# A change to a kernel

A Trainium2 kernel in raw Bass. Each change is traced through the code before it is run; then its result is given, and at the end why.

## The inputs

From the reference program:

~~~python
D_MODEL = 1024
BATCH = 1
SEQ = 2048
DEPTH = 1
MIX_W = 256
N_BRANCH = 4
CONV_A = 3
SC_HEADS = 4
POOL_WINDOWS = (2, 4, 8, 16)
POOL_GROUPS = len(POOL_WINDOWS)
POOL_GC = MIX_W // POOL_GROUPS
S5_GROUP_CH = 16
S5_GROUPS = MIX_W // S5_GROUP_CH
S5_STATE = 64
S5_EIG_CLIP = -1e-4
LRU_HEADS = 4
LRU_HD = MIX_W // LRU_HEADS
LRU_CONV = 4
LRU_C = 8.0
COLS_A = 3 * MIX_W
COLS_B = MIX_W
COLS_C = MIX_W
COLS_D = 2 * MIX_W
IN_COLS = COLS_A + COLS_B + COLS_C + COLS_D
N_GROUPS = 4
EXP_PER_GROUP = 8
N_EXPERTS = N_GROUPS * EXP_PER_GROUP
TOP_K = 2
D_EXPERT = 512
MOE_BLOCK = 128
EPS = 1e-6
kernel_name = "hybrid_gated_conv_pool_s5_rglru_hmoe"
~~~

The reference program's inputs, by name, type and shape:

~~~text
x: float32 [1, 2048, 1024]
norm1_g: float32 [1, 1024]
w_in: float32 [1, 1024, 1792]
conv_a_w: float32 [1, 3, 256]
pool_w: float32 [1, 4, 64, 64]
pool_b: float32 [1, 4, 64]
pool_scale: float32 [1, 256]
s5_lambda_re: float32 [1, 16, 64]
s5_lambda_im: float32 [1, 16, 64]
s5_log_step: float32 [1, 16]
s5_b_re: float32 [1, 16, 64, 16]
s5_b_im: float32 [1, 16, 64, 16]
s5_c_re: float32 [1, 16, 16, 64]
s5_c_im: float32 [1, 16, 16, 64]
s5_d: float32 [1, 256]
s5_glu_w: float32 [1, 256, 256]
s5_glu_b: float32 [1, 256]
lru_conv_w: float32 [1, 4, 256]
lru_conv_b: float32 [1, 256]
lru_wa: float32 [1, 4, 64, 64]
lru_ba: float32 [1, 4, 64]
lru_wx: float32 [1, 4, 64, 64]
lru_bx: float32 [1, 4, 64]
lru_lambda: float32 [1, 256]
merge_gate_w: float32 [1, 1024, 4096]
merge_gate_b: float32 [1, 4096]
branch_w: float32 [1, 4, 256, 1024]
w_out: float32 [1, 1024, 1024]
norm2_g: float32 [1, 1024]
router_group_w: float32 [1, 1024, 4]
router_group_b: float32 [1, 4]
router_expert_w: float32 [1, 1024, 32]
router_expert_b: float32 [1, 32]
expert_w1: float32 [1, 32, 1024, 512]
expert_w3: float32 [1, 32, 1024, 512]
expert_w2: float32 [1, 32, 512, 1024]
final_norm_g: float32 [1024]
~~~

## The kernel

This version passes the check below. Parts that the changes do not touch are left out, as marked.

~~~python
import math
from contextlib import ExitStack
import concourse.bass as bass
from concourse import mybir
F32 = mybir.dt.float32
F32R = mybir.dt.float32r
I32 = mybir.dt.int32
U32 = mybir.dt.uint32
ALU = mybir.AluOpType
ACT = mybir.ActivationFunctionType
AX = mybir.AxisListType
ds = bass.ds
P = 128
T = 2048
D = 1024
KD = D // P
# ... lines 17 to 19 left out
NBR = 4
G, EPG = 4, 8
E = G * EPG
DE = 512
FE = DE // P
R = G + E
HB = P // 2
PARTS = 5
BOTH, HIGH, LOW = slice(0, P), slice(HB, HB + P), slice(HB + P, HB + 2 * P)
NSTEP = (T - P) // HB
NB = 94
# ... lines 31 to 34 left out
class Ring:
# ... lines 36 to 39 left out
    def bank(self, use):
# ... lines 41 to 43 left out
class Steps:
    def __init__(self, eng, sem, per=0):
        self.eng, self.sem, self.per, self.n, self.base = eng, sem, per, 0, 0
# ... lines 47 to 51 left out
    def settle(self):
        self.eng.wait_ge(self.sem, self.base + self.n)
# ... lines 54 to 76 left out
def mix_branches(nc, io, dram, held_sems):
    CT = 512
    CH = T // CT
# ... lines 80 to 85 left out
    with ExitStack() as ctx:
        def sb(name, shape, dt=F32):
            return ctx.enter_context(nc.sbuf_tensor(name, shape, dt))
        def sem(name):
            held_sems.append(nc.alloc_semaphore(name))
            return held_sems[-1]
        ps = [ctx.enter_context(nc.psum_tensor(f"mixps{i}", [P, CT], F32)) for i in range(8)]
# ... lines 93 to 102 left out
        gr = Ring(sem("act_tile_full"), sem("act_tile_free"), ps[0:2], g_uses)
        br = Ring(sem("dve_tile_full"), sem("dve_tile_free"), ps[2:4], b_uses)
# ... lines 105 to 108 left out
        ident = sb("ident", [P, P])
# ... lines 110 to 133 left out
        xT = sb("xT", [P, KD, CT])
# ... lines 135 to 167 left out
        y_full, y_free, y_pre, y_sq, y_u, y_t, yg_full, glu_t = (sem("y_full"), sem("y_free"), sem("y_pre"), sem("y_sq"),
# ... lines 169 to 214 left out
        def _(sp):
# ... lines 216 to 219 left out
            def load_x(first):
                for t in range(TC):
                    sp.dma_start(xin[:, t], io["x"][0, ds(first + t * P, P), :]).then_inc(x_in[t], 16)
            def store_xT(first):
                sp.dma_start(dram["xT"][:, :, ds(first, CT)].rearrange("k p t -> p k t"), xT[:]).then_inc(xT_out, 16)
# ... lines 225 to 228 left out
            sp.dma_start(g1[:], io["norm1_g"][0].rearrange("(k p) -> p k", p=P), allow_slow_non_contiguous=True).then_inc(g1_in, 16)
            for dst, src in angle_params:
                sp.dma_start(dst, src, allow_slow_non_contiguous=True).then_inc(angle_in, 16)
            for i in range(len(FIRST_F)):
                load_win(i)
            for dst, src in params:
                sp.dma_start(dst, src, allow_slow_non_contiguous=True).then_inc(par_in, 16)
            sp.wait_ge(bd_zero, 1)
            for i, nm in enumerate(("pool_w", "lru_wa", "lru_wx")):
                for g in range(4):
                    q = 64 * (g % 2)
                    sp.dma_start(bd[q:q + 64, i, g // 2, q:q + 64], io[nm][0, g]).then_inc(bd_in, 16)
# ... lines 241 to 249 left out
            def trip(c, last):
                gb, bb = held(sp, c * GPER + PRE), held(sp, c * BPER)
                c8 = held(sp, c * 8)
                ahead, nxt = held(sp, ((c + 2) % CH) * CT), held(sp, c * CT + CT)
# ... lines 254 to 270 left out
                for i, b in enumerate((1, 3, 0, 2)):
                    sp.wait_ge(ys_full, c8 + 2 * i + 2)
                    sp.sem_inc(passed, 1)
                    sp.dma_start(dram["ys"][b, :, :, ds(c * CT, CT)].rearrange("j p t -> p j t"), ys[:, b]).then_inc(ys_out[b], 16)
# ... lines 275 to 283 left out
        def _(pool):
            pool.memset(bd[:], 0.0).then_inc(bd_zero, 1)
            pool.memset(ident[:], 0.0).then_inc(idz, 1)
# ... lines 287 to 308 left out
        def _(act):
# ... lines 310 to 315 left out
            def scale_rows(c):
                act.wait_ge(rst_set, c + 1)
                for t in range(TC):
                    act.activation(xin[:, t], xin[:, t], ACT.Copy, scale=rst[:, t:t + 1]).then_inc(xh_full, 1)
            def copy_xT(c, base):
                act.wait_ge(xT_out, c * 16 + 16)
                for k in range(KD):
                    act.wait_ge(gr.full, base + k + 1)
                    act.activation(xT[:, k], gr.bank(("t", k))[:], ACT.Copy, scale=g1[:, k:k + 1]).then_inc(gr.free, 1)
            def evac_first(c):
                for f in FIRST_F:
                    act.wait_ge(gr.full, first_turn(c, f))
                    act.activation(DST[f], gr.bank(("f", f))[:], ACT.Copy).then_inc(gr.free, 1)
# ... lines 329 to 338 left out
            for i in range(2):
                for u in range(2):
                    act.activation(BT[i][:, u], ps[4 + i][:, u * P:(u + 1) * P], ACT.Copy).then_inc(pre_a, 1)
                    act.activation(CTr[i][:, u], ps[6 + i][:, u * P:(u + 1) * P], ACT.Copy,
                                   scale=(1.0 if i == 0 else -1.0)).then_inc(pre_a, 1)
            def trip(c, last):
                gb, c8 = held(act, c * GPER + PRE), held(act, c * 8)
                def evac(dst, f):
                    act.wait_ge(gr.full, gb + gr.turn(("f", f)))
                    act.activation(dst, gr.bank(("f", f))[:], ACT.Copy).then_inc(gr.free, 1)
                for n, f in enumerate(SLOT_F):
                    if f in (4, 5):
                        continue
                    if f in (12, 13):
                        act.wait_ge(gr.full, gb + gr.turn(("f", f)))
                        act.activation(lq[:, f - 12], gr.bank(("f", f))[:], ACT.Square).then_inc(lru_a, 1)
# ... lines 355 to 368 left out
                    if n == 5:
                        for j in range(2):
                            act.wait_ge(gl_u, c * 2 + j + 1)
                            act.activation(lq[:, j], lq[:, j], ACT.Tanh, scale=GELU_S).then_inc(gl_t, 1)
                    if n == 7:
                        for j in range(2):
                            act.wait_ge(lru_q, c * 2 + j + 1)
                            act.activation(lru[:, j, 3], lru[:, j, 3], ACT.Sqrt, scale=-0.25).then_inc(lru_m, 1)
# ... lines 377 to 385 left out
                for j in range(2):
                    act.wait_ge(y_u, c * 2 + j + 1)
                    act.activation(yq[:, j], yq[:, j], ACT.Tanh, scale=GELU_S).then_inc(y_t, 1)
# ... lines 389 to 402 left out
        def _(pe):
# ... lines 404 to 411 left out
            def turn_x(c, base):
                pe.wait_ge(xh_full, c * TC + TC)
                for k in range(KD):
                    pe.wait_ge(gr.free, base + k + 1)
                    for t in range(TC):
                        last = pe.transpose(gr.bank(("t", k))[:, t * P:(t + 1) * P], xin[:, t, k * P:(k + 1) * P], ident[:])
                    last.then_inc(gr.full, 1)
# ... lines 419 to 434 left out
            def trip(c, last_trip):
                gb, bb, sb_ = held(pe, c * GPER + PRE), held(pe, c * BPER), held(pe, c * NS)
                pe.wait_ge(gr.free, first_turn(c, 9) + 2)
                for n, f in enumerate(SLOT_F):
# ... lines 439 to 447 left out
                    if n == 3:
                        for j in range(2):
                            pe.wait_ge(xc_full, c * 2 + j + 1)
                            for i, nm in enumerate(("r", "i")):
                                pe.wait_ge(gr.free, gb + gr.turn((nm, j)))
                                pe.matmul(gr.bank((nm, j))[:], bd[:, 1 + i, j], xc[:, j], start=True, stop=True).then_inc(gr.full, 1)
                    if n == 7:
                        for j in range(2):
                            pe.wait_ge(pooled, c * 2 + j + 1)
                            pe.wait_ge(br.free, bb + br.turn(("pool", j)))
                            pe.matmul(br.bank(("pool", j))[:], bd[:, 0, j], ys[:, 1, j], start=True, stop=True).then_inc(br.full, 1)
                    if 2 <= n < NS + 2:
                        s = n - 2
                        u, q = s // 4, 32 * (s % 4)
                        if s % 4 == 0:
                            pe.wait_ge(y_free, c * 2 + u + 1)
# ... lines 464 to 481 left out
        def _(dve):
# ... lines 483 to 486 left out
            dve.sem_inc(y_free, 1)
# ... lines 488 to 535 left out
            dve.tensor_copy(tcos[:, :, 0:1], pt(CO).unsqueeze(2)).then_inc(unit_rot, 1)
            dve.tensor_copy(tsin[:, :, 0:1], pt(ST).unsqueeze(2)).then_inc(unit_rot, 1)
# ... lines 538 to 600 left out
            def trip(c, last):
# ... lines 602 to 684 left out
                def conv_a(j):
                    stood(2 + j)
                    dve.wait_ge(br.full, bb + br.turn(("f", 4 + j)))
                    dve.tensor_tensor(va[:, j, 2:2 + CT], br.bank(("f", 4 + j))[:], bgcg[:, 2 + j], ALU.mult).then_inc(br.free, 1)
# ... lines 689 to 698 left out
                def y_in(u):
                    dve.wait_ge(y_full, cs + 4 * u + 4)
                    dve.scalar_tensor_tensor(yg[:, u], su[:, u], vec[:, SD, u:u + 1], yps[:], ALU.mult, ALU.add).then_inc(y_free, 1)
                    dve.wait_ge(y_free, c2 + u + 2)
# ... lines 703 to 743 left out
            with dve.Fori(0, CH - 1) as c:
                trip(c, False)
            trip(CH - 1, True)
def merge_branches(nc, io, dram, logits, done_sems):
    TM = 512
    TRIPS = T // TM
# ... lines 750 to 755 left out
    PIECE = 4
    PIECES = (KD + 2 * NBR) // PIECE
    SU = NBR
    assert PIECES == MT == 4
    with ExitStack() as ctx:
        def sb(name, shape, dt=F32):
            return ctx.enter_context(nc.sbuf_tensor(name, shape, dt))
        def sem(name):
            return ctx.enter_context(nc.semaphore(name))
        ps = [ctx.enter_context(nc.psum_tensor(f"mrgps{i}", [P, 512], F32)) for i in range(5)]
        act_hi, act_lo = sb("act_hi", [P, KD + 2 * NBR, TM], F32R), sb("act_lo", [P, KD + 2 * NBR, TM], F32R)
        act_raw = sb("act_raw", [P, 2, PIECE * TM])
        merged = sb("merged", [P, KD, TM])
        wout = sb("wout", [P, KD, D])
        w_raw = sb("w_raw", [P, NBR, WK, P])
        w_hi, w_lo = sb("w_hi", [P, 2, WK, P], F32R), sb("w_lo", [P, 2, WK, P], F32R)
        gt, tmp = sb("gt", [P, TM]), sb("tmp", [P, TM])
        xr, xn = sb("xr", [P, 2, D]), sb("xn", [P, 2, D])
        xnT = sb("xnT", [P, KD, P])
        sqj = sb("sqj", [P, D])
        g2 = sb("g2", [P, D])
        rw = sb("rw", [P, KD, R])
        rb = sb("rb", [P, R])
# ... lines 779 to 784 stand in the diff
        r_full, r_free = sem("router_full"), sem("router_free")
        par_in, idz, idn = sem("m_params_in"), sem("m_ident_zero"), sem("m_ident")
        w_in, w_hi_set, w_split = [sem(f"mw_in{k}") for k in range(NBR)], sem("w_hi_set"), sem("w_split")
        act_in, act_hi_set, act_split = [sem(f"acts_in{i}") for i in range(2)], sem("act_hi_set"), sem("act_split")
        wout_in = sem("wout_in")
        x_in, h_out, n_out = ([sem(f"{n}{i}") for i in range(2)] for n in ("xr_in", "h_out", "n_out"))
        h_done, sq_done, n_full = sem("h_done"), sem("h_squared"), sem("xn_full")
        half_b, dstep, passed = sem("half_bias"), sem("m_dve_step"), sem("m_passed")
        nc.clear_and_free_semaphores(done_sems)
        block = ctx.enter_context(nc.Block())
        params = ((mb[:], io["merge_gate_b"][0].rearrange("(k d p) -> p k d", k=NBR, p=P)),
                  (g2[:], io["norm2_g"][0:1].partition_broadcast(P)),
                  (rw[:, :, 0:G], io["router_group_w"][0].rearrange("(k p) n -> p k n", p=P)),
                  (rw[:, :, G:R], io["router_expert_w"][0].rearrange("(k p) n -> p k n", p=P)),
                  (rb[:, 0:G], io["router_group_b"][0:1].partition_broadcast(P)),
                  (rb[:, G:R], io["router_expert_b"][0:1].partition_broadcast(P)))
        @block.sync
        def _(sp):
            def load_piece(m, c):
                cols = ds(m * TM, TM)
                if c < PIECES // 2:
                    src = dram["xT"][PIECE * c:PIECE * (c + 1), :, cols].rearrange("k p t -> p k t")
                else:
                    b = 2 * (c - PIECES // 2)
                    src = dram["ys"][b:b + 2, :, :, cols].rearrange("b j p t -> p (b j) t")
                sp.dma_start(act_raw[:, c % 2].rearrange("p (k t) -> p k t", t=TM), src).then_inc(act_in[c % 2], 16)
            def load_weights(k, d):
                sp.dma_start(w_raw[:, k, 0:KD], io["merge_gate_w"][0, :, ds(k * D + d * P, P)].rearrange("(k p) n -> p k n", p=P))\
                  .then_inc(w_in[k], 16)
                sp.dma_start(w_raw[:, k, KD:WK], io["branch_w"][0, k, :, ds(d * P, P)].rearrange("(k p) n -> p k n", p=P))\
# ... lines 815 to 823 left out
            for dst, src in params:
                sp.dma_start(dst, src, allow_slow_non_contiguous=True).then_inc(par_in, 16)
            sp.dma_start(wout[:], io["w_out"][0].rearrange("(k p) n -> p k n", p=P)).then_inc(wout_in, 16)
# ... lines 827 to 829 left out
            with sp.Fori(0, TRIPS) as m:
                with sp.Fori(0, KD) as d:
                    for k in range(NBR):
                        sp.wait_ge(w_split, (m * KD + d) * SU + (k + 1))
                        load_weights(k, (d + 1) % KD)
                m8 = sp.snap(m * MT)
                def load_x(t):
                    sp.wait_ge(h_out[t % 2], 16 * (MT // 2) * m + 16 * (t // 2) + 16)
                    sp.dma_start(xr[:, t % 2], io["x"][0, ds(m * TM + t * P, P), :]).then_inc(x_in[t % 2], 16)
                load_x(0)
                load_x(1)
                for c in range(2):
                    sp.wait_ge(act_split, m * PIECES + (PIECES + c - 1))
                    load_piece((m + 1) % TRIPS, c)
                for t in range(MT):
                    if t + 2 < PIECES:
                        sp.wait_ge(act_split, m * PIECES + (PIECES + t + 1))
                        load_piece((m + 1) % TRIPS, t + 2)
                    sp.wait_ge(h_done, m8 + t + 1)
                    sp.dma_start(dram["h"][ds(m * TM + t * P, P), :], xr[:, t % 2]).then_inc(h_out[t % 2], 16)
                    sp.wait_ge(n_full, m8 + t + 1)
                    sp.dma_start(dram["xn"][ds(m * TM + t * P, P), :], xn[:, t % 2]).then_inc(n_out[t % 2], 16)
                    if t + 2 < MT:
                        load_x(t + 2)
            for i in range(2):
                sp.wait_ge(h_out[i], 16 + 16 * TRIPS * MT // 2)
                sp.wait_ge(n_out[i], 16 + 16 * TRIPS * MT // 2)
            for k in range(NBR):
                sp.wait_ge(w_in[k], 32 * (1 + TRIPS * KD))
        @block.gpsimd
        def _(pool):
            pool.memset(ident[:], 0.0).then_inc(idz, 1)
# ... lines 862 to 867 stand in the diff
            def piece_high(n, c):
                act.wait_ge(act_in[c % 2], n * 16)
                act.sem_inc(passed, 1)
                act.activation(act_hi[:, PIECE * c:PIECE * (c + 1)].rearrange("p k t -> p (k t)"), act_raw[:, c % 2],
                               ACT.Copy).then_inc(act_hi_set, 1)
            def weights_high(n, k):
                act.wait_ge(w_in[k], n * 32)
                act.sem_inc(passed, 1)
                act.activation(w_hi[:, k % 2].rearrange("p k n -> p (k n)"), w_raw[:, k].rearrange("p k n -> p (k n)"),
                               ACT.Copy).then_inc(w_hi_set, 1)
            piece_high(1, 0)
            weights_high(1, 0)
# ... lines 880 to 882 left out
            with act.Fori(0, TRIPS) as m:
                with act.Fori(0, KD) as d:
                    gb = act.snap(m * GPER + d * SU)
                    md = act.snap(m * KD + d)
                    for k in range(NBR):
# ... lines 888 to 891 left out
                        act.activation(gt[:], gbank[k % 2][:], ACT.Tanh, scale=0.5, bias=mb[:, k, ds(d, 1)]).then_inc(g_free, 1)
                gb = act.snap(m * GPER + KD * SU)
# ... lines 894 to 898 left out
                def turn(t):
                    act.wait_ge(r_full, m8 + t + 1)
                    for h in range(2):
                        act.wait_ge(g_full, gb + 2 * t + h + 1)
                        act.activation(xnT[:, 4 * h:4 * h + 4, :].rearrange("p k t -> p (k t)"), gbank[h][:],
                                       ACT.Copy).then_inc(g_free, 1)
# ... lines 905 to 913 left out
        def _(pe):
            pe.sem_inc(r_full, 1)
            pe.wait_ge(idn, 1)
            with pe.Fori(0, TRIPS) as m:
                with pe.Fori(0, KD) as d:
                    base = pe.snap(m * GPER + d * SU)
                    first = pe.snap((m * KD + d) * SU)
                    pieces = pe.snap(m * PIECES + 1)
                    def product(bank, k, w_tiles, a_tile):
                        for kk in w_tiles:
# ... lines 924 to 926 left out
                            for w, x in ((w_hi, act_hi), (w_hi, act_lo), (w_lo, act_hi)):
                                last = pe.matmul(bank[:], w[:, k % 2, kk], x[:, a], start=(kk == w_tiles[0] and x is act_hi and w is w_hi),
                                                 stop=(kk == w_tiles[-1] and w is w_lo))
                        return last
                    for k in range(NBR):
                        pe.wait_ge(w_split, first + k + 1)
                        pe.wait_ge(g_free, base + k + 1)
                        product(gbank[k % 2], k, range(KD), 0).then_inc(g_full, 1)
# ... lines 935 to 973 left out
        def _(dve):
# ... lines 975 to 977 left out
            def piece_low(n, c):
                dve.wait_ge(act_hi_set, n)
                hi = act_hi[:, PIECE * c:PIECE * (c + 1)].rearrange("p k t -> p (k t)")
                dve.tensor_tensor(act_lo[:, PIECE * c:PIECE * (c + 1)].rearrange("p k t -> p (k t)"), act_raw[:, c % 2],
                                  hi.bitcast(F32), ALU.subtract).then_inc(act_split, 1)
            def weights_low(n, k):
                dve.wait_ge(w_hi_set, n)
                hi, lo = (w[:, k % 2].rearrange("p k n -> p (k n)") for w in (w_hi, w_lo))
                dve.tensor_tensor(lo, w_raw[:, k].rearrange("p k n -> p (k n)"), hi.bitcast(F32), ALU.subtract).then_inc(w_split, 1)
# ... lines 987 to 993 left out
            with dve.Fori(0, TRIPS) as m:
# ... lines 995 to 1030 left out
                def logit(t):
                    dve.wait_ge(r_full, m8 + t + 2)
                    dve.tensor_tensor(logits[:, ds(m8 + t, 1), :].rearrange("p a r -> p (a r)"), rps[:, 0:R], rb[:], ALU.add).then_inc(r_free, 1)
# ... lines 1034 to 1046 left out
def route(nc, logits, table, pos, wts, ends, wt):
    with ExitStack() as ctx:
        def sb(name, shape, dt=F32):
            return ctx.enter_context(nc.sbuf_tensor(name, shape, dt))
        def sem(name):
            return ctx.enter_context(nc.semaphore(name))
# ... lines 1053 to 1078 left out
        def _(pool):
            kw = dict(allow_small_or_imprecise_dtypes=True)
            pool.iota(io_g[:], [[1, G]], base=0, channel_multiplier=0, **kw).then_inc(consts, 1)
            pool.iota(io_e[:], [[1, E]], base=0, channel_multiplier=0, **kw).then_inc(consts, 1)
# ... lines 1083 to 1085 left out
            pool.iota(io_over[:], [[HB, NSTEP]], base=P, channel_multiplier=0, **kw).then_inc(consts, 1)
# ... lines 1087 to 1120 left out
        def _(dve):
# ... lines 1122 to 1140 left out
            for g in range(G):
                s.mark(TTc(em[:, :, EPG * g:EPG * (g + 1)], lgE[:, :, EPG * g:EPG * (g + 1)],
                           gd[:, :, g:g + 1].to_broadcast([P, TT, EPG]), ALU.add))
            s.settle()
            s.link(dve.tensor_reduce(m1[:], em[:], AX.X, ALU.max))
            first_hot(oh[0][:], em[:], m1[:], io_e[:], E, eq[:], ei[:, :, 0])
# ... lines 1147 to 1149 left out
            first_hot(oh[1][:], em[:], m2[:], io_e[:], E, eq[:], ei[:, :, 1])
# ... lines 1151 to 1163 left out
            s.link(TTc(big[:], cnt[:].unsqueeze(2).to_broadcast([P, E, NSTEP]), io_over[:].unsqueeze(1).to_broadcast([P, E, NSTEP]), ALU.is_gt))
# ... lines 1165 to 1168 left out
            s.mark(dve.memset(ends[:, 0:1], 0))
            s.mark(dve.tensor_copy(ends[:, 1:E + 1], nbi[:]))
            s.link(dve.tensor_scalar(nbe[:], nbi[:], -1.0, float(RANKS), ALU.add, ALU.mult))
            s.link(TTc(off[:].rearrange("p t e -> p (t e)"), rank_ps[:], cum[:].rearrange("p t e -> p (t e)"), ALU.add))
            s.link(TTc(off[:], off[:], row(nbe[:], E), ALU.add))
# ... lines 1174 to 1178 left out
            s.mark(dve.tensor_scalar(posq[:], pos[:], HB.bit_length() - 1, RANKS // HB - 1, ALU.logical_shift_right, ALU.bitwise_and))
# ... lines 1180 to 1186 left out
            s.link(dve.scalar_tensor_tensor(slotf[:], backm[:], -float(HB), slotf[:], ALU.mult, ALU.add))
            s.link(TTc(ei[:], ei[:], blkf[:], ALU.add))
            s.link(dve.scalar_tensor_tensor(posf[:], ei[:], float(HB), slotf[:], ALU.mult, ALU.add))
# ... lines 1190 to 1194 left out
                dve.sem_inc(uv_ready, 1)
            dve.wait_ge(tab_ready, 1)
            s.link(dve.tensor_copy(table[:], tab_ps[:, 0:NBT]))
class ExpertWeights:
    def __init__(self, ctx, nc, io):
        def sb(name, shape, dt):
            return ctx.enter_context(nc.sbuf_tensor(name, shape, dt))
        def sem(name):
            return ctx.enter_context(nc.semaphore(name))
        self.io = io
        self.raw13, self.hi13, self.lo13 = (sb(f"w13_{n}", [P, 4, KD * P * 2], dt) for n, dt in (("raw", F32), ("hi", F32R), ("lo", F32R)))
        self.raw2, self.hi2, self.lo2 = (sb(f"w2_{n}", [P, FE, D], dt) for n, dt in (("raw", F32), ("hi", F32R), ("lo", F32R)))
        self.in13, self.in2 = [sem(f"w13_in{i}") for i in range(4)], sem("w2_in")
# ... lines 1208 to 1216 stand in the diff
        act.wait_ge(self.in13[i], e * 16 + 16)
        act.activation(self.hi13[:, i], self.raw13[:, i], ACT.Copy).then_inc(self.high13, 1)
    def write_high2(self, act, e):
        act.wait_ge(self.in2, e * 16 + 16)
        for f in range(FE):
            act.activation(self.hi2[:, f], self.raw2[:, f], ACT.Copy).then_inc(self.high2, 1)
    def write_low13(self, eng, e, i):
        eng.wait_ge(self.high13, e * 4 + (i + 1))
        eng.tensor_tensor(self.lo13[:, i], self.raw13[:, i], self.hi13[:, i].bitcast(F32), ALU.subtract).then_inc(self.split13, 1)
    def write_low2(self, eng, e):
        for f in range(FE):
            eng.wait_ge(self.high2, e * 4 + (f + 1))
            eng.tensor_tensor(self.lo2[:, f], self.raw2[:, f], self.hi2[:, f].bitcast(F32), ALU.subtract).then_inc(self.split2, 1)
def run_experts(nc, dram, table, ends, wt):
    HC = 256
    with ExitStack() as ctx:
        def sb(name, shape, dt=F32):
            return ctx.enter_context(nc.sbuf_tensor(name, shape, dt))
# ... lines 1235 to 1251 stand in the diff
        h_turned, h_high, h_split = sem("h_turned"), sem("h_high"), sem("h_split")
        y_ps, y_free, y_out = sem("y_psum"), sem("y_read"), [sem(f"y_out{i}") for i in range(2)]
        high_set, sum_set, y_high_set, x_both = sem("h_high_set"), sem("h_sum_set"), sem("y_high_set"), sem("x_both")
        passed = sem("x_passed")
        block = ctx.enter_context(nc.Block())
        def over_blocks(eng, half_block, block_of):
            def expert(e, split):
                b0 = eng.value_load(ends[0:1, ds(e, 1)], min_val=0, max_val=NB - 1)
                b1 = eng.value_load(ends[0:1, ds(e + 1, 1)], min_val=1, max_val=NB - 1)
                last = eng.snap(b1 - 1)
                with eng.If(b0 < last):
                    with eng.Fori(b0, last) as g:
                        half_block(g, e)
                block_of(last, e, split)
            with eng.Fori(0, E - 1) as e:
                expert(e, True)
# ... lines 1268 to 1289 stand in the diff
                pool.wait_ge(turned, g * 2 + 2)
                pool.sem_inc(passed, 1)
                pool.tensor_copy(idx[:], table[:, ds(g, 1)]).then_inc(idx_set, 1)
                pool.wait_ge(idx_set, g + 1)
                pool.sem_inc(passed, 1)
                pool.indirect_dma_start(xg[:], None, dram["xn"], bass.IndirectOffsetOnAxis(idx[:], 0)).then_inc(gathered, 16)
            def half_block(g, e):
                gather(g + 2)
            def one(g, e, split):
                gather(g + 2)
                if split:
                    wt.write_low2(pool, pool.snap(e + 1))
            gather(0)
            pool.memset(ident[:], 0.0).then_inc(idz, 1)
# ... lines 1304 to 1310 stand in the diff
            pool.wait_ge(gathered, total * 16 + 32)
            pool.sem_inc(passed, 1)
        @block.tensor
        def _(pe):
            def turn_x(g, h):
                if h == 0:
                    pe.wait_ge(gathered, g * 16 + 16)
                for k in range(4):
                    last = pe.transpose(tbank[h][:, k * P:(k + 1) * P], xg[:, (4 * h + k) * P:(4 * h + k + 1) * P], ident[:])
                last.then_inc(turned, 1)
# ... lines 1321 to 1376 stand in the diff
            turn_x(0, 0)
            turn_x(0, 1)
            with pe.Fori(0, E) as e:
                b0 = pe.value_load(ends[0:1, ds(e, 1)], min_val=0, max_val=NB - 1)
                b1 = pe.value_load(ends[0:1, ds(e + 1, 1)], min_val=1, max_val=NB - 1)
                e4 = pe.snap(e * 4)
                final = pe.snap(b1 - 1)
                with pe.If(b0 < final):
                    with pe.Fori(b0, final) as g:
                        half_block(g, e4)
                one(final, e4)
        @block.scalar
        def _(act):
            act.sem_inc(y_free, 3)
            act.sem_inc(tanh_d, 1)
            act.sem_inc(h_high, 1)
            for n in range(2):
                act.sem_inc(y_out[n], 16)
# ... lines 1395 to 1422 stand in the diff
                for n in range(2):
                    act.wait_ge(y_free, g * 2 + (n + 4))
# ... lines 1425 to 1443 stand in the diff
                    act.wait_ge(y_out[n], g * 16 + 16)
                    act.activation(ysb[:, n], ybank[n][:], ACT.Copy, scale=0.5).then_inc(y_free, 1)
                    act.wait_ge(y_free, g * 2 + (n + 4))
                    act.dma_start(dram["y"][ds(act.snap(g + e) * HB, P), n * 512:(n + 1) * 512], ysb[:, n]).then_inc(y_out[n], 16)
                if nxt is not None:
                    wt.write_high2(act, nxt)
            high_x(0, 0)
            high_x(0, 1)
            over_blocks(act, half_block, one)
            total = act.value_load(ends[0:1, E:E + 1], min_val=1, max_val=NB - 1)
            for n in range(2):
                act.wait_ge(y_out[n], total * 16 + 16)
            act.sem_inc(passed, 1)
        @block.vector
        def _(dve):
            dve.memset(hg[:], 0.0).then_inc(gated, 1)
# ... lines 1460 to 1484 stand in the diff
                turned_x = tbank[h][:].rearrange("p (k t) -> p k t", t=P)
                hi, lo, lo_half = (xT[:, 4 * h:4 * h + 4, part] for part in (HIGH, LOW, slice(0, HB)))
# ... lines 1487 to 1515 stand in the diff
            over_blocks(dve, half_block, one)
def combine(nc, io, dram, pos, wts, out):
    with ExitStack() as ctx:
        def sb(name, shape, dt=F32):
            return ctx.enter_context(nc.sbuf_tensor(name, shape, dt))
        def sem(name):
            return ctx.enter_context(nc.semaphore(name))
        B, Q = 8, 2
        y = [sb(f"cy{k}", [P, B, D]) for k in range(2)]
        h = sb("ch", [P, B, D])
        o = sb("co", [P, B, D])
        sqj = sb("csq", [P, 2, D])
        fg = sb("fg", [P, D])
# ... lines 1529 to 1536 left out
        def _(sp):
            def load_h(i):
                sp.dma_start(h[:, i % B], dram["h"][i * P:(i + 1) * P, :]).then_inc(h_in[i % B // Q], 16)
            for i in range(B):
                load_h(i)
                if i == 1:
                    sp.dma_start(fg[:], io["final_norm_g"].rearrange("(a n) -> a n", a=1).partition_broadcast(P)).then_inc(fg_in, 16)
# ... lines 1544 to 1551 left out
        def _(pool):
# ... lines 1553 to 1555 left out
            for i in range(TT):
# ... lines 1557 to 1559 left out
                for k in range(2):
                    pool.indirect_dma_start(y[k][:, b], None, dram["y"], bass.IndirectOffsetOnAxis(idx[:, k, i:i + 1], 0)).then_inc(y_in[b], 16)
# ... lines 1562 to 1570 left out
        def _(dve):
# ... lines 1572 to 1579 left out
            def norms(q):
                first = q * Q
                four = slice(first % B, first % B + Q)
                dve.wait_ge(sq, first + Q)
                s.link(dve.tensor_scalar(msq[:, four], ssq[:, four], 1.0 / D, EPS, ALU.mult, ALU.add))
# ... lines 1585 to 1597 left out
def trunk(nc, io, out):
    dram = {
        "xT": nc.dram_tensor("xn1_feature_major", [KD, P, T], F32, kind="Internal").ap(),
        "ys": nc.dram_tensor("branches", [NBR, 2, P, T], F32, kind="Internal").ap(),
        "h": nc.dram_tensor("residual", [T, D], F32, kind="Internal").ap(),
        "xn": nc.dram_tensor("xn2", [T, D], F32, kind="Internal").ap(),
        "y": nc.dram_tensor("expert_rows", [(NB + E) * HB, D], F32, kind="Internal").ap(),
    }
    with ExitStack() as ctx:
# ... lines 1607 to 1609 left out
        ends = ctx.enter_context(nc.sbuf_tensor("ends", [P, E + 1], I32))
        mix_sems = []
        mix_branches(nc, io, dram, mix_sems)
        with nc.sbuf_tensor("logits", [P, TT, R], F32) as logits:
            merge_branches(nc, io, dram, logits, mix_sems)
            with ExitStack() as weights_ctx:
                wt = ExpertWeights(weights_ctx, nc, io)
# ... lines 1617 to 1623 left out
def kernel(**inputs):
# ... lines 1625 to 1629 left out
    arrays, io = {}, {}
    for name in _INS:
        a = _np.ascontiguousarray(inputs[name])
        arrays[f"in_{name}_dram"] = a
        io[name] = nc.dram_tensor(f"in_{name}_dram", a.shape, _mybir.dt.from_np(a.dtype), kind="ExternalInput").ap()
# ... lines 1635 to 1638 left out
~~~

## The check

Each version is built for the chip and then run in the instruction-level simulator with its race detector on. The run must end, and the outputs must be finite and agree with the reference within bounds. A version can fail by a data race, a semaphore race, a deadlock, NaN or inf, wrong values, a read of memory that it has not written, or a refusal by the build. The simulator fills memory that was never written with NaN and refuses most reads of bytes that still belong to an earlier tile.

## Change 1, to the kernel above

~~~diff
--- before.py
+++ after.py
@@ -779,6 +779,9 @@
         mb = sb("mb", [P, NBR, KD])
         ident = sb("m_ident", [P, P])
         ssq, msq, rst, rh, rt = (sb(f"m_st{i}", [P, 2]) for i in range(5))
+        FILL = (NB + E) * HB // (TRIPS * KD)
+        zeros = sb("zeros", [FILL // 2, 256])
+        zeros_set, zeros_out = sem("zeros_set"), sem("zeros_out")
         GPER = BPER = KD * SU + 2 * MT
         g_full, g_free, b_full, b_free = sem("gate_full"), sem("gate_free"), sem("prod_full"), sem("prod_free")
         gbank, bbank, rps = ps[0:2], ps[2:4], ps[4]
@@ -862,6 +865,13 @@
             pool.wait_ge(idz, 1)
             pool.affine_select(out=ident[:], in_=ident[:], compare_op=ALU.not_equal, fill=1.0, base=0,
                                pattern=[[-1, P]], channel_multiplier=1).then_inc(idn, 1)
+            pool.memset(zeros[:], 0.0).then_inc(zeros_set, 1)
+            pool.wait_ge(zeros_set, 1)
+            with pool.Fori(0, TRIPS * KD) as i:
+                pool.wait_ge(w_split, i * SU + 1)
+                pool.dma_start(dram["y"][ds(i * FILL, FILL), :].rearrange("(p r) (q n) -> p (r q) n", r=2, n=256),
+                               zeros[:].unsqueeze(1).to_broadcast([FILL // 2, 2 * D // 256, 256])).then_inc(zeros_out, 16)
+            pool.wait_ge(zeros_out, 16 * TRIPS * KD)
         @block.scalar
         def _(act):
             act.sem_inc(g_free, 2)
@@ -1208,9 +1218,9 @@
         self.last13, self.last2 = self.lo13, self.lo2
         self.high13, self.split13, self.high2, self.split2 = sem("w13_high"), sem("w13_split"), sem("w2_high"), sem("w2_split")
     def load13(self, eng, e, i):
-        j, name = i // 2, ("expert_w1", "expert_w3")[i % 2]
-        src = self.io[name][0, ds(e, 1), :, j * 256:(j + 1) * 256].rearrange("o (k p) n -> p (o k) n", p=P)
-        eng.dma_start(self.raw13[:, i].rearrange("p (k n) -> p k n", n=256), src).then_inc(self.in13[i], 16)
+        name, q = ("expert_w1", "expert_w3")[i // 2], KD * P // 2 * (i % 2)
+        src = self.io[name][0, ds(e, 1), q:q + KD * P // 2, :].rearrange("o (k p) n -> p (o k) n", p=P)
+        eng.dma_start(self.raw13[:, i].rearrange("p (k n) -> p k n", n=DE), src).then_inc(self.in13[i], 16)
     def load2(self, eng, e):
         eng.dma_start(self.raw2[:], self.io["expert_w2"][0, ds(e, 1)].rearrange("o (k p) n -> p (o k) n", p=P)).then_inc(self.in2, 16)
     def write_high13(self, act, e, i):
@@ -1235,17 +1245,16 @@
         def sem(name):
             return ctx.enter_context(nc.semaphore(name))
         ps = [ctx.enter_context(nc.psum_tensor(f"exps{i}", [P, 512], F32)) for i in range(8)]
-        tbank, hbank, gbank, ybank = ps[0:2], ps[2:4], ps[4:6], ps[6:8]
+        tbank, gate_ps, up_ps, tail_ps, ybank = ps[0:2], ps[2], ps[3:5], ps[5], ps[6:8]
+        hbank = (tail_ps, gate_ps)
         xg = sb("xg", [P, D])
         xT = sb("xT_parts", [P, KD, PARTS * HB], F32R)
         idx = sb("idx", [P, 1], I32)
-        th, gg, hg = sb("th", [P, 2, HC]), sb("gg", [P, 2, HC]), sb("hg", [P, 2, HC])
+        th, gg, hg = sb("th", [P, DE]), sb("gg", [P, DE]), sb("hg", [P, 2, HC])
         hT = sb("hT_parts", [P, FE, PARTS * HB], F32R)
-        hrow, hs, yrow = (sb(n, [HB, 2, 512]) for n in ("h_high_rows", "h_sums", "y_high_rows"))
+        hrow, yrow = (sb(n, [HB, 2, 512]) for n in ("h_high_rows", "y_high_rows"))
         ysb = sb("ysb", [P, 2, 512])
         ident = sb("x_ident", [P, P])
-        zeros = sb("zeros", [HB, D])
-        zeros_set, zeros_out = sem("zeros_set"), sem("zeros_out")
         idz, idn = sem("x_ident_zero"), sem("x_ident_set")
         idx_set, gathered, turned, x_high, x_split = sem("idx_set"), sem("gathered"), sem("x_turned"), sem("x_high"), sem("x_split")
         h_ps, tanh_d, gate_d, gated = sem("h_psum"), sem("h_tanh"), sem("h_gate"), sem("h_gated")
@@ -1268,22 +1277,12 @@
             expert(E - 1, False)
         @block.sync
         def _(sp):
-            total = sp.value_load(ends[0:1, E:E + 1], min_val=1, max_val=NB - 1)
-            def fill(n):
-                with sp.If(total + n < NB):
-                    sp.dma_start(dram["y"][ds((n * -1 + (NB + E - 1)) * HB, HB), :], zeros[:]).then_inc(zeros_out, 16)
-            sp.wait_ge(zeros_set, 1)
             with sp.Fori(0, E - 1) as e:
                 for i in range(4):
                     sp.wait_ge(wt.split13, e * 4 + (i + 1))
                     wt.load13(sp, e + 1, i)
                 sp.wait_ge(wt.split2, e * 4 + 4)
                 wt.load2(sp, e + 1)
-                fill(e * 2)
-                fill(e * 2 + 1)
-            with sp.Fori(0, total) as g:
-                sp.sem_inc(zeros_out, 16)
-            sp.wait_ge(zeros_out, NB * 16)
         @block.gpsimd
         def _(pool):
             def gather(g):
@@ -1304,7 +1303,6 @@
             pool.wait_ge(idz, 1)
             pool.affine_select(out=ident[:], in_=ident[:], compare_op=ALU.not_equal, fill=1.0, base=0,
                                pattern=[[-1, P]], channel_multiplier=1).then_inc(idn, 1)
-            pool.memset(zeros[:], 0.0).then_inc(zeros_set, 1)
             gather(1)
             over_blocks(pool, half_block, one)
             total = pool.value_load(ends[0:1, E:E + 1], min_val=1, max_val=NB - 1)
@@ -1321,56 +1319,52 @@
             def turn_h(g, j):
                 pe.wait_ge(gated, g * 2 + (j + 4))
                 for c in range(2):
-                    last = pe.transpose(gbank[j][:, c * P:(c + 1) * P], hg[:, j, c * P:(c + 1) * P], ident[:])
+                    last = pe.transpose(hbank[j][:, c * P:(c + 1) * P], hg[:, j, c * P:(c + 1) * P], ident[:])
                 last.then_inc(h_turned, 1)
-            def expand(g, e4, products):
+            def expand(bank, w, cols, e4, products):
+                for k in range(KD):
+                    if k % 4 == 0:
+                        pe.wait_ge(wt.split13, e4 + (2 * w + k // 4 + 1))
+                    part = slice(k % 4 * DE + cols.start, k % 4 * DE + cols.stop)
+                    for n, (x, weights) in enumerate(products(xT, k, wt.hi13, wt.lo13)):
+                        last = pe.matmul(bank[:, 0:cols.stop - cols.start], x, weights[:, 2 * w + k // 4, part],
+                                         start=(k + n == 0), stop=(k == KD - 1 and weights is wt.last13))
+                last.then_inc(h_ps, 1)
+            def contract(g, f, products):
+                if f % 2 == 0:
+                    pe.wait_ge(h_split, g * 2 + (f // 2 + 2))
+                for c in range(2):
+                    if f == 0:
+                        pe.wait_ge(y_free, g * 2 + (c + 2))
+                    for n, (x, weights) in enumerate(products(hT, f, wt.hi2, wt.lo2)):
+                        last = pe.matmul(ybank[c][:], x, weights[:, f, c * 512:(c + 1) * 512],
+                                         start=(f + n == 0), stop=(f == FE - 1 and weights is wt.last2))
+                    if f == FE - 1:
+                        last.then_inc(y_ps, 1)
+            def products_of(g, e4, products):
+                expand(gate_ps, 0, slice(0, DE), e4, products)
                 for j in range(2):
-                    pe.wait_ge(gated, g * 2 + (j + 2))
-                    for w in range(2):
-                        pe.wait_ge(wt.split13, e4 + (2 * j + w + 1))
-                        for k in range(KD):
-                            cols = slice(k * HC, (k + 1) * HC)
-                            for n, (x, weights) in enumerate(products(xT, k, wt.hi13, wt.lo13)):
-                                last = pe.matmul(hbank[j][:, w * HC:(w + 1) * HC], x, weights[:, 2 * j + w, cols],
-                                                 start=(k + n == 0), stop=(k == KD - 1 and weights is wt.last13))
-                    last.then_inc(h_ps, 1)
-            def contract(g, j, products):
-                pe.wait_ge(h_split, g * 2 + (j + 2))
-                for f in (2 * j, 2 * j + 1):
-                    for c in range(2):
-                        if f == 0:
-                            pe.wait_ge(y_free, g * 2 + (c + 2))
-                        for n, (x, weights) in enumerate(products(hT, f, wt.hi2, wt.lo2)):
-                            last = pe.matmul(ybank[c][:], x, weights[:, f, c * 512:(c + 1) * 512],
-                                             start=(f + n == 0), stop=(f == FE - 1 and weights is wt.last2))
-                        if f == FE - 1:
-                            last.then_inc(y_ps, 1)
+                    expand(up_ps[j], 1, slice(j * HC, (j + 1) * HC), e4, products)
+                turn_h(g, 0)
+                turn_x(g + 1, 0)
+                turn_x(g + 1, 1)
+                pe.wait_ge(wt.split2, e4 + 4)
+                contract(g, 0, products)
+                turn_h(g, 1)
+                for f in range(1, FE):
+                    contract(g, f, products)
             def block_products(parts, k, hi, lo):
                 return (parts[:, k, HIGH], hi), (parts[:, k, LOW], hi), (parts[:, k, HIGH], lo)
             def half_products(parts, k, hi, lo):
                 return (parts[:, k, BOTH], hi), (parts[:, k, BOTH], lo)
             def half_block(g, e4):
                 pe.wait_ge(x_both, g * 2 + 2)
-                expand(g, e4, half_products)
-                turn_h(g, 0)
-                turn_x(g + 1, 0)
-                pe.wait_ge(wt.split2, e4 + 4)
-                contract(g, 0, half_products)
-                turn_h(g, 1)
-                turn_x(g + 1, 1)
-                contract(g, 1, half_products)
+                products_of(g, e4, half_products)
             def one(g, e4):
                 pe.wait_ge(x_split, g * 2 + 2)
-                expand(g, e4, block_products)
-                turn_h(g, 0)
-                turn_x(g + 1, 0)
-                turn_x(g + 1, 1)
-                turn_h(g, 1)
-                pe.wait_ge(wt.split2, e4 + 4)
-                contract(g, 0, block_products)
-                contract(g, 1, block_products)
+                products_of(g, e4, block_products)
             pe.sem_inc(turned, 2)
-            pe.sem_inc(h_ps, 1)
+            pe.sem_inc(h_ps, 2)
             pe.sem_inc(h_turned, 1)
             pe.sem_inc(y_ps, 1)
             pe.wait_ge(idn, 1)
@@ -1395,28 +1389,29 @@
             def high_x(g, h):
                 act.wait_ge(turned, g * 2 + (h + 3))
                 act.activation(xT[:, 4 * h:4 * h + 4, HIGH], tbank[h][:].rearrange("p (k t) -> p k t", t=P), ACT.Copy).then_inc(x_high, 1)
-            def tanh(g, j):
-                act.wait_ge(h_ps, g * 2 + (j + 2))
-                act.activation(th[:, j], hbank[j][:, 0:HC], ACT.Tanh, scale=0.5).then_inc(tanh_d, 1)
+            def tanh(g):
+                act.wait_ge(h_ps, g * 3 + 3)
+                act.activation(th[:], gate_ps[:], ACT.Tanh, scale=0.5).then_inc(tanh_d, 1)
+            def half_tanh(g):
+                act.wait_ge(h_ps, g * 3 + 3)
+                act.activation(hrow[:, 0], gate_ps[HB:P, :], ACT.Copy).then_inc(high_set, 1)
+                act.wait_ge(sum_set, g * 3 + 1)
+                act.activation(th[0:HB], gate_ps[0:HB, :], ACT.Tanh, scale=0.5).then_inc(tanh_d, 1)
             def high_rows(g, j):
-                act.wait_ge(h_ps, g * 2 + (j + 2))
-                act.activation(hrow[:, j], hbank[j][HB:P, :], ACT.Copy).then_inc(high_set, 1)
-            def half_tanh(g, j):
-                act.wait_ge(sum_set, g * 2 + (j + 1))
-                act.activation(th[0:HB, j], hs[:, j, 0:HC], ACT.Tanh, scale=0.5).then_inc(tanh_d, 1)
+                act.wait_ge(h_ps, g * 3 + (j + 4))
+                act.activation(hrow[:, 1, j * HC:(j + 1) * HC], up_ps[j][HB:P, 0:HC], ACT.Copy).then_inc(high_set, 1)
             def high_h(g, j, n):
                 act.wait_ge(h_turned, g * 2 + (j + 2))
-                act.activation(hT[:, 2 * j:2 * j + 2, HIGH][:, :, 0:n], gbank[j][:, 0:HC].rearrange("p (f t) -> p f t", t=P)[:, :, 0:n],
+                act.activation(hT[:, 2 * j:2 * j + 2, HIGH][:, :, 0:n], hbank[j][:, 0:HC].rearrange("p (f t) -> p f t", t=P)[:, :, 0:n],
                                ACT.Copy).then_inc(h_high, 1)
             def half_block(g, e):
+                half_tanh(g)
                 high_rows(g, 0)
-                half_tanh(g, 0)
                 high_rows(g, 1)
                 high_h(g, 0, HB)
-                half_tanh(g, 1)
                 high_x(g + 1, 0)
+                high_x(g + 1, 1)
                 high_h(g, 1, HB)
-                high_x(g + 1, 1)
                 for n in range(2):
                     act.wait_ge(y_ps, g * 2 + (n + 2))
                     act.activation(yrow[:, n], ybank[n][HB:P, :], ACT.Copy, scale=0.5).then_inc(y_high_set, 1)
@@ -1425,19 +1420,15 @@
                     act.dma_start(dram["y"][ds(act.snap(g + e) * HB, HB), n * 512:(n + 1) * 512], ysb[0:HB, n]).then_inc(y_out[n], 16)
             def one(g, e, split):
                 nxt = act.snap(e + 1) if split else None
-                tanh(g, 0)
-                if nxt is not None:
-                    for i in range(2):
-                        wt.write_high13(act, nxt, i)
-                tanh(g, 1)
-                act.sem_inc(high_set, 2)
+                tanh(g)
+                act.sem_inc(high_set, 3)
                 act.sem_inc(y_high_set, 2)
                 high_h(g, 0, P)
                 high_x(g + 1, 0)
                 high_x(g + 1, 1)
                 high_h(g, 1, P)
                 if nxt is not None:
-                    for i in range(2, 4):
+                    for i in range(4):
                         wt.write_high13(act, nxt, i)
                 for n in range(2):
                     act.wait_ge(y_ps, g * 2 + (n + 2))
@@ -1460,25 +1451,31 @@
             dve.wait_ge(gated, 1)
             dve.sem_inc(gated, 2)
             dve.sem_inc(h_split, 1)
-            dve.sem_inc(gate_d, 1)
-            def gate(g, j):
-                dve.wait_ge(tanh_d, g * 2 + (j + 2))
-                dve.scalar_tensor_tensor(gg[:, j], th[:, j], 1.0, hbank[j][:, 0:HC], ALU.add, ALU.mult).then_inc(gate_d, 1)
-                dve.wait_ge(gate_d, g * 2 + (j + 2))
-                dve.tensor_tensor(hg[:, j], gg[:, j], hbank[j][:, HC:2 * HC], ALU.mult).then_inc(gated, 1)
-            def half_gate(g, j):
-                dve.wait_ge(high_set, g * 2 + (j + 1))
-                dve.tensor_tensor(hs[:, j], hbank[j][0:HB, :], hrow[:, j], ALU.add).then_inc(sum_set, 1)
-                dve.wait_ge(tanh_d, g * 2 + (j + 2))
-                dve.wait_ge(sum_set, g * 2 + (j + 1))
-                dve.scalar_tensor_tensor(gg[0:HB, j], th[0:HB, j], 1.0, hs[:, j, 0:HC], ALU.add, ALU.mult).then_inc(gate_d, 1)
-                dve.wait_ge(gate_d, g * 2 + (j + 2))
-                dve.tensor_tensor(hg[0:HB, j], gg[0:HB, j], hs[:, j, HC:2 * HC], ALU.mult).then_inc(gated, 1)
+            def gate(g):
+                dve.wait_ge(tanh_d, g + 1)
+                dve.scalar_tensor_tensor(gg[:], th[:], 1.0, gate_ps[:], ALU.add, ALU.mult).then_inc(gate_d, 1)
+            def gate_up(g, j):
+                dve.wait_ge(gate_d, g + 1)
+                dve.wait_ge(h_ps, g * 3 + (j + 4))
+                dve.tensor_tensor(hg[:, j], gg[:, j * HC:(j + 1) * HC], up_ps[j][:, 0:HC], ALU.mult).then_inc(gated, 1)
+            def half_gate(g):
+                dve.wait_ge(high_set, g * 3 + 1)
+                dve.tensor_tensor(gate_ps[0:HB, :], gate_ps[0:HB, :], hrow[:, 0], ALU.add).then_inc(sum_set, 1)
+                dve.wait_ge(tanh_d, g + 1)
+                dve.wait_ge(sum_set, g * 3 + 1)
+                dve.scalar_tensor_tensor(gg[0:HB], th[0:HB], 1.0, gate_ps[0:HB, :], ALU.add, ALU.mult).then_inc(gate_d, 1)
+            def half_gate_up(g, j):
+                cols = slice(j * HC, (j + 1) * HC)
+                dve.wait_ge(high_set, g * 3 + (j + 2))
+                dve.tensor_tensor(up_ps[j][0:HB, 0:HC], up_ps[j][0:HB, 0:HC], hrow[:, 1, cols], ALU.add).then_inc(sum_set, 1)
+                dve.wait_ge(gate_d, g + 1)
+                dve.wait_ge(sum_set, g * 3 + (j + 2))
+                dve.tensor_tensor(hg[0:HB, j], gg[0:HB, cols], up_ps[j][0:HB, 0:HC], ALU.mult).then_inc(gated, 1)
             def low_h(g, j, n):
                 dve.wait_ge(h_high, g * 2 + (j + 2))
                 hi = hT[:, 2 * j:2 * j + 2, HIGH][:, :, 0:n]
                 lo = hT[:, 2 * j:2 * j + 2, LOW if n == P else slice(0, HB)]
-                dve.tensor_tensor(lo, gbank[j][:, 0:HC].rearrange("p (f t) -> p f t", t=P)[:, :, 0:n], hi.bitcast(F32),
+                dve.tensor_tensor(lo, hbank[j][:, 0:HC].rearrange("p (f t) -> p f t", t=P)[:, :, 0:n], hi.bitcast(F32),
                                   ALU.subtract).then_inc(h_split, 1)
             def low_x(g, h):
                 dve.wait_ge(x_high, g * 2 + (h + 1))
@@ -1487,29 +1484,29 @@
                 dve.tensor_tensor(lo_half, turned_x[:, :, 0:HB], hi[:, :, 0:HB].bitcast(F32), ALU.subtract).then_inc(x_both, 1)
                 dve.tensor_tensor(lo, turned_x, hi.bitcast(F32), ALU.subtract).then_inc(x_split, 1)
             def half_block(g, e):
-                half_gate(g, 0)
-                half_gate(g, 1)
+                half_gate(g)
+                half_gate_up(g, 0)
+                half_gate_up(g, 1)
                 low_h(g, 0, HB)
                 low_x(g + 1, 0)
+                low_x(g + 1, 1)
                 low_h(g, 1, HB)
-                low_x(g + 1, 1)
                 for n in range(2):
                     dve.wait_ge(y_high_set, g * 2 + (n + 1))
                     dve.wait_ge(y_out[n], g * 16 + 16)
                     dve.scalar_tensor_tensor(ysb[0:HB, n], ybank[n][0:HB, :], 0.5, yrow[:, n], ALU.mult, ALU.add).then_inc(y_free, 1)
             def one(g, e, split):
                 nxt = dve.snap(e + 1) if split else None
-                gate(g, 0)
-                if nxt is not None:
-                    wt.write_low13(dve, nxt, 0)
-                gate(g, 1)
-                dve.sem_inc(sum_set, 2)
+                gate(g)
+                gate_up(g, 0)
+                gate_up(g, 1)
+                dve.sem_inc(sum_set, 3)
                 low_h(g, 0, P)
                 low_x(g + 1, 0)
                 low_x(g + 1, 1)
                 low_h(g, 1, P)
                 if nxt is not None:
-                    for i in range(1, 4):
+                    for i in range(4):
                         wt.write_low13(dve, nxt, i)
             low_x(0, 0)
             low_x(0, 1)
~~~

### Trace

1. The hunks, in order.
- Merge setup: adds `FILL`, `zeros` `[FILL // 2, 256]`, `zeros_set`, `zeros_out`.
- Merge gpsimd: memset of `zeros`, then 32 DMAs that fill `dram["y"]`, paced by `w_split`.
- `load13`: slot i now holds half the rows (512) and all 512 columns of w1 (i = 0, 1) or w3 (i = 2, 3).
- Experts setup: banks renamed to `gate_ps`=ps[2], `up_ps`=ps[3:5], `tail_ps`=ps[5], `hbank=(tail_ps, gate_ps)`; `th`, `gg` become `[P, DE]`; `hs` and the old `zeros` go.
- Experts sync and gpsimd: the old fill and its memset go.
- PE: `expand` and `contract` are reshaped, `products_of` is new; the `h_ps` start goes from 1 to 2.
- Scalar: one tanh per block; `high_rows` and `half_tanh` are reshaped; `high_set` counts 3 per block; all four `write_high13` move later.
- Vector: `sem_inc(gate_d, 1)` goes; `gate` and `half_gate` are reshaped, `gate_up` and `half_gate_up` are new; `sum_set` counts 3 per block.

2. Fill size. (94+32)·64 = 8064 rows over 4·8 = 32 trips gives `FILL` = 252, exact. The destination view is p = 126, (r q) = 2·4 = 8 with q step 256 and r step 1024, so it merges to `[126, 8, 256]`. The source is `zeros` broadcast to `[126, 8, 256]`. The last trip covers rows 7812 to 8063. A repeated source is allowed by the Trainium skill's DMA page; only repeated destinations are barred. The shapes close.

3. Fill ordering. `pool.wait_ge(zeros_set, 1)` precedes the first DMA. The pacing wait reaches 31·4+1 = 125, below the 128 splits of the 32 (m, d) pairs. The final wait is 512 = 32·16, the full count, so all fills have landed before this block's gpsimd program ends. The expert writes to `y` come in a later block. This closes.

4. SBUF in merge, in bytes per partition.
- `act_hi` and `act_lo` 65536, `act_raw` 16384, `merged` 16384, `wout` 32768.
- `w_raw` 20480 (WK = 10), `w_hi`/`w_lo` 20480, `gt`/`tmp` 4096, `xr`/`xn` 16384.
- `xnT`, `sqj`, `g2` 12288; `rw` 1152, `rb` 144, `mb` 128, `ident` 512, statistics 40, `zeros` 1024.

The sum is 207800. `logits` 2304 and `ends` 132 give 210236. The left-out table and positions are a few hundred bytes by their apparent shapes. The Trainium skill's SBUF page gives about 208 KiB usable, 212992 bytes. About 2 KiB should remain, so no refusal is shown here.

5. Weight layout. `raw13[:, i]` has 2048 elements, viewed as 4 by 512. `expand` reads slot `2 * w + k // 4`, part `k % 4 * DE`. For k = 5, w = 1 that is slot 3, columns 512 to 1023, which is w3 rows 640 to 767. That matches `xT[:, 5]`. The wait `e4 + (2 * w + k // 4 + 1)` = e4+4 matches slot 3. This closes.

6. Can Scalar overwrite `hi13` while PE still reads it? In `one`, `write_high13` follows `high_h(g, 1, P)`, which waits `h_turned` 2g+3. That comes from `turn_h(g, 1)`, after every expand matmul, and matmuls complete in program order per the Trainium skill's TensorE page. `lo13` follows through `high13`. This closes.

7. Counts of `h_ps`: start 2; gate product 3g+3, up products 3g+4 and 3g+5. `tanh(g)` waits 3g+3; `gate_up` waits 3g+4+j. For g = 0 these are 3, 4, 5. This closes.

8. Counts of `gated`: memset 1, plus 2, gives 3; `gate_up(g, j)` brings it to 2g+4+j, and `turn_h` waits exactly that. `high_set` gives 3g+1, 3g+2, 3g+3 and `sum_set` the same, with 3 added in `one`. These close.

9. Reuse of `gate_ps`. `turn_h(g, 1)` writes it after `gated` 2g+5, issued after both `gate_up` calls. `expand(g+1)` overwrites it after `contract(g, 2)` has waited `h_split` 2g+3, raised once `low_h(g, 1)` has read it. `tbank` is rewritten by `turn_x(g+1, h)` only after `turn_h(g, 0)` has waited on a gate that follows `low_x(g, 1)` on the Vector queue. No cycle appears.

10. Operands of `half_gate`: one PSUM input, one SBUF input, F32 output in PSUM, all starting at partition 0. The PSUM page allows one tensor input from PSUM and 4-byte writes. This closes.

11. Counts of `gate_d`: the start of 1 is removed, one increment per block follows, and the waits read `g + 1`. After `gate(0)` the value is 1. This closes.

12. Does `tanh_d` follow the same change? The Scalar prologue, between two hunks and untouched, still runs `act.sem_inc(tanh_d, 1)`. One increment per block now follows, so `tanh(g)` or `half_tanh(g)` brings it to g+2. The old wait was `g * 2 + (j + 2)`: 2 for the first tanh, agreeing with the start of 1. The new `dve.wait_ge(tanh_d, g + 1)` asks for 1 at g = 0, which the prologue alone provides. For g = 5 it asks for 6, reached by `tanh(4)`. Every wait is one short.

13. Does anything else order the read in `gate`? Its only wait is that one, and then `scalar_tensor_tensor(gg[:], th[:], 1.0, gate_ps[:], ...)` issues. At g = 0 Vector has just finished `low_x(0, 1)`, which releases PE through `x_split`. If the first block is `one`, Vector reads `gate_ps` while PE is only starting its gate matmuls there, and reads `th` before `tanh(0)` writes it. The `h_ps` wait sits in `gate_up`, after this read. So the PE write to `gate_ps` and the Scalar write to `th` are both unordered with the Vector read.

14. The half path. `half_gate` waits `high_set` 3g+1, so PE's gate product is ordered. After `sum_set` 3g+1, Vector reads `th[0:HB]` and `gate_ps[0:HB, :]`. Scalar's tanh is released by the same `sum_set` value, writes `th[0:HB]` and reads the same bank and quadrants. Nothing orders the pair: `th` is read and written at once, and two engines meet in one PSUM bank, which the PSUM page counts as a collision even for two reads. `gate_up` and `half_gate_up` wait only on `gate_d`, `h_ps`, `high_set` and `sum_set`, which do not repair `gg`.

15. Weighing. Fill, space, weight layout and the other counters closed. The `tanh_d` wait is one low in every block, on either path and every schedule. The forecast is a data race on `th` and `gate_ps` in the first expert block. Wrong values, or a read of an unwritten `th`, would be consequences of the same missing order. The unwritten read is the nearest rival as first report, but earlier phases may well have used those bytes, and the detector sees the unordered pair in any case.

Verdict before the run: it fails with a data race (chance of passing: 3 in 100).

### Result

The version read memory that it had not written, or went out of bounds.

~~~text
RuntimeError: Attempt to read data for sbuf tensor th (id: 138) accessed memory that's potentially conflicting with
  - cum (line 1060, 
~~~

## Trying a fix

Steps 12 and 13 found this fault. The message, cut after line 1060, shows its effect: `th` (id 138) was read before `tanh(0)` or `half_tanh(0)` had written it, while its bytes still counted as those of `cum`. Removing the one start covers both waits.

~~~diff
--- before.py
+++ after.py
@@ -1383,5 +1383,4 @@
         def _(act):
             act.sem_inc(y_free, 3)
-            act.sem_inc(tanh_d, 1)
             act.sem_inc(h_high, 1)
             for n in range(2):
~~~

`tanh_d` now reaches g+1 only when block g's tanh completes, so `gate` and `half_gate` read `th` after its write; through `h_ps` or `sum_set`, the gate product is ordered too. The other starts agree with their waits, and recounting both paths shows no cycle, since neither tanh waits on anything that Vector issues behind that block's `tanh_d` wait. A fault later in the experts phase, hidden by this early stop, is the remaining risk. Chance of passing: 88 in 100.

The patched version passed the check.

The pass agrees with the count: with the start removed neither path reads `th` before its block's tanh completes; the patched version was not run on a chip. It cures the fault and adds no wait that the change did not already have, and every part of the change stays. Raising both waits to `g + 2` would serve as well. The other hunks passed only together with it, so none is proven alone.

## Why change 1 failed

The deciding rule comes from the check's text, which refuses most reads of bytes still belonging to an earlier tile. Before the change, `dve.wait_ge(tanh_d, g * 2 + (j + 2))` protected the first read of `th` by asking for one more than the start gave.

A run on a chip could go wrong: Vector could use stale `th` and, in `one`, an unfinished product, and could meet another engine in one PSUM bank, which the PSUM page calls an error.

The trace in hindsight. Steps 12 and 13 reached the cause, and the error is in the ranking of step 15. It set the unwritten read aside because "earlier phases may well have used those bytes". That was taken to make the read harmless to the checker, but under this check earlier use by another tile does not prevent the refusal.

Step 13 had already placed the read before any write of `th`, so the refusal could come at the read itself, before a later write completes a racing pair.

Step 1 overstates one move: only slots 0 and 1 of `write_high13` leave their old place, since slots 2 and 3 already stood after `high_h(g, 1, P)`. Nothing in the failure rests on this.

To carry over. When a change alters how many times per block a semaphore is raised, recount its start increments on every engine together with its first wait. If a first wait that guards a read is met by the start alone, and nothing else orders the write, the first read of a fresh tile can precede any write. Where its bytes still belong to an earlier tile, this check can refuse that read before any race is reported.
